# A change to a kernel

A Trainium2 kernel in raw Bass. Each change is traced through the code before it is run; then its result is given, and at the end why.

## The inputs

From the reference program:

~~~python
D_MODEL = 1024
BATCH = 1
SEQ = 256
DEPTH = 2
ATTN_WIDTH = D_MODEL // 2
HEAD_DIM = 64
N_ATTN_HEADS = ATTN_WIDTH // HEAD_DIM
DILATED_PATTERNS = ((128, 1), (512, 4), (2048, 16))
REL_BUCKETS = 32
REL_MAX_DISTANCE = 1024
SSM_WIDTH = D_MODEL - ATTN_WIDTH
SSM_GROUP = 16
SSM_GROUPS = SSM_WIDTH // SSM_GROUP
SSM_STATE = 64
STEP_MIN = 1e-3
STEP_MAX = 1e-1
PEER_HEADS = 8
PEER_KEYS = 128
PEER_EXPERTS = PEER_KEYS * PEER_KEYS
PEER_QUERY_DIM = 128
PEER_TOPK = 16
PEER_CHUNK = 128
EPS = 1e-6
NEG_INF = -1e30
kernel_name = "hybrid_dilated_attn_s5_peer_encoder"
_drawn_inputs = setup_inputs
def setup_inputs(seed: int = 0) -> dict:
    key = jax.random.key(seed)
    ks = jax.random.split(key, 24)
    f32 = jnp.float32
    def nrm(k, shape, scale):
        return jax.random.normal(k, shape, f32) * scale
    mix_in = 3 * ATTN_WIDTH + SSM_WIDTH
    ssm_shape = (DEPTH, 2, SSM_GROUPS, SSM_STATE)
    return {
        "x": nrm(ks[0], (BATCH, SEQ, D_MODEL), 1.0),
        "w_in": nrm(ks[1], (DEPTH, D_MODEL, mix_in), D_MODEL ** -0.5),
        "w_out": nrm(ks[2], (DEPTH, D_MODEL, D_MODEL), D_MODEL ** -0.5),
        "rel_bias": nrm(ks[3], (REL_BUCKETS, N_ATTN_HEADS), 0.5),
        "g_attn": 1.0 + nrm(ks[4], (DEPTH, ATTN_WIDTH), 0.05),
        "g_ssm": 1.0 + nrm(ks[5], (DEPTH, SSM_WIDTH), 0.05),
        "norm_mix": 1.0 + nrm(ks[6], (DEPTH, D_MODEL), 0.05),
        "norm_ffn": 1.0 + nrm(ks[7], (DEPTH, D_MODEL), 0.05),
        "lam_re": -0.5 + nrm(ks[8], ssm_shape, 0.01),
        "lam_im": math.pi * jnp.arange(SSM_STATE, dtype=f32) + nrm(ks[9], ssm_shape, 0.01),
        "log_step": jax.random.uniform(ks[10], (DEPTH, 2, SSM_GROUPS), f32,
                                       minval=math.log(STEP_MIN), maxval=math.log(STEP_MAX)),
        "b_re": nrm(ks[11], (DEPTH, 2, SSM_GROUPS, SSM_STATE, SSM_GROUP), (2 * SSM_GROUP) ** -0.5),
        "b_im": nrm(ks[12], (DEPTH, 2, SSM_GROUPS, SSM_STATE, SSM_GROUP), (2 * SSM_GROUP) ** -0.5),
        "c_re": nrm(ks[13], (DEPTH, 2, SSM_GROUPS, SSM_GROUP, SSM_STATE), (2 * SSM_STATE) ** -0.5),
        "c_im": nrm(ks[14], (DEPTH, 2, SSM_GROUPS, SSM_GROUP, SSM_STATE), (2 * SSM_STATE) ** -0.5),
        "d_skip": nrm(ks[15], (DEPTH, SSM_WIDTH), 1.0),
        "w_glu": nrm(ks[16], (DEPTH, SSM_WIDTH, 2 * SSM_WIDTH), SSM_WIDTH ** -0.5),
        "w_query": nrm(ks[17], (DEPTH, D_MODEL, PEER_HEADS * PEER_QUERY_DIM), D_MODEL ** -0.5),
        "sub_keys": nrm(ks[18], (DEPTH, 2, PEER_HEADS, PEER_KEYS, PEER_QUERY_DIM // 2),
                         (PEER_QUERY_DIM // 2) ** -0.5),
        "expert_u": nrm(ks[19], (DEPTH, PEER_EXPERTS, D_MODEL), D_MODEL ** -0.5),
        "expert_v": nrm(ks[20], (DEPTH, PEER_EXPERTS, D_MODEL), PEER_HEADS ** -0.5),
        "norm_final": 1.0 + nrm(ks[21], (D_MODEL,), 0.05),
    }
def setup_inputs(seed=0):
    import zlib
    import numpy as np
    out = dict(_drawn_inputs(seed))
    spreads = {}
    factors = {}
    for name, (base, spread) in spreads.items():
        noise = np.random.default_rng([zlib.crc32(name.encode()), seed]).standard_normal(out[name].shape)
        drawn = base * np.exp(spread * noise) if base else spread * noise
        out[name] = __import__('jax').numpy.asarray(drawn.astype(out[name].dtype))
    for name, factor in factors.items():
        out[name] = (out[name] * factor).astype(out[name].dtype)
    return out
~~~

## The kernel

This version passes the check below. Parts that the changes do not touch are left out, as marked.

~~~python
import concourse.bass as bass
from concourse import mybir
from contextlib import ExitStack
F32 = mybir.dt.float32
F32R = mybir.dt.float32r
U32 = mybir.dt.uint32
ALU = mybir.AluOpType
ACT = mybir.ActivationFunctionType
AX = mybir.AxisListType
P = 128
D = 1024
S = 256
DEPTH = 2
AW = 512
HD = 64
NH = 8
NQ = 4
DC = D // P
TT = S // P
NT = 8
# ... lines 21 to 25 left out
ROUND = 12582912.0
# ... lines 27 to 34 left out
TOEP = 2 * S
# ... lines 36 to 39 left out
SLOTS = 6
# ... lines 41 to 59 left out
def encoder(nc, x, w_in, w_out, w_glu, w_query, keys, expert_u, expert_v, rel_bias, gains,
            norm_final, ssm_par, ssm_b, ssm_c, consts, bucket_rows, out):
    ctx = ExitStack()
    with ctx:
        def sb(name, shape, dt=F32):
            return ctx.enter_context(nc.sbuf_tensor(name, shape, dt))
        def sem(name):
            return ctx.enter_context(nc.semaphore(name))
        cst = sb("cst", [P, NCONST])
        ident, antiident, iota = cst[:, 0:P], cst[:, P:2 * P], cst[:, 2 * P:3 * P]
        steps_ab = cst[:, 3 * P:3 * P + 32]
        iota16 = cst[:, 2 * P:2 * P + TOPK]
        gain = sb("gain", [P, 28])
        g_mix, g_ffn, g_cat, d_skip = gain[:, 0:8], gain[:, 8:16], gain[:, 16:24], gain[:, 24:28]
        tiny = sb("tiny", [P, 5])
        eps_c, half_pi_c, one_c, quarter_c, half_c = (tiny[:, i:i + 1] for i in range(5))
# ... lines 76 to 99 left out
        arena = sb("arena", [P, PK * S])
        gates = arena[:, :].rearrange("p (c t) -> p c t", t=S)
        at = [0]
        def take(words):
            at[0] += words
            assert at[0] <= PK * S
            return arena[:, at[0] - words:at[0]]
        xs_f = take(TT * D)
        xs = xs_f.rearrange("p (a n) -> p a n", a=TT)
        angle = take(NQ * NT * 32).rearrange("p (n j) -> p n j", j=32)
        par = take(3 * 32).rearrange("p (k n) -> p k n", k=3)
        sm = take(24 * 32).rearrange("p (k n) -> p k n", k=24)
        PAR_READ = -(-at[0] // S)
        c_low_f = take(3 * 2 * NT * 32)
        c_half = [f.rearrange("p (j n m) -> p j n m", j=3, n=2 * NT) for f in (c_low_f, side[:, :])]
        bias_at = at[0]
        bias_f = take(NH * 3 * P)
        bias = bias_f.rearrange("p (h n) -> p h n", h=NH)
# ... lines 118 to 121 left out
        raw_at = at[0]
# ... lines 123 to 126 left out
        attn_f = take(TT * AW)
        attn = attn_f.rearrange("p (a n) -> p a n", a=TT)
        C_RAW = NQ * NT * 2 * 32
        C_TMP = 2 * 2 * NT * 32
# ... lines 131 to 134 left out
        turn_f = take(SLOTS * 2 * S)
        state = turn_f.rearrange("p (s r t) -> p s r t", s=SLOTS, r=2)
        turn2 = take(2 * 2 * S).rearrange("p (s r t) -> p s r t", s=2, r=2)
# ... lines 138 to 144 left out
        w_out_sb = arena[:, big:big + DC * D].rearrange("p (k n) -> p k n", k=DC)
        xn = arena[:, big + DC * D:big + DC * D + TT * D].rearrange("p (a n) -> p a n", a=TT)
        GFIN_READ = -(-(at[0] + D) // S)
# ... lines 148 to 158 stand in the diff
        hT_f = take(DC * S)
        hT = hT_f.rearrange("p (k t) -> p k t", k=DC)
        mixn = hT_f.rearrange("p (a n) -> p a n", a=TT)
        wq_slot = [f.rearrange("p (k n) -> p k n", k=DC) for f in (attn_f, slots)]
        key_slot = v_sb
        at[0] = big
        assert big + DC * D + TT * D >= EARLY * S
        def again(words):
# ... lines 167 to 185 left out
        assert at[0] <= stat_end - 32
        xb = xs
        gfin = b_f[:, 0:D]
        rows_sb = sel_T[0:33, 0:2, :].rearrange("p k t -> p (k t)")
# ... lines 190 to 205 stand in the diff
            return sum(n % NT not in DVE_TILES for n in range(m))
        ps = ctx.enter_context(nc.psum_tensor("ps", [P, 8, 512], F32))
        toep_d = nc.dram_tensor("toep_scratch", [NH, TOEP], F32, kind="Internal")
# ... lines 209 to 215 stand in the diff
        s_toep_sb = sem("s_toep_sb")
        s_toep_d = sem("s_toep_d")
        s_gain = sem("s_gain")
        s_par = sem("s_par")
        s_bias = sem("s_bias")
        s_layer = sem("s_layer")
        s_xsum = sem("s_xsum")
        s_rms = sem("s_rms")
        s_rstd = sem("s_rstd")
        s_xn = sem("s_xn")
        s_tr = sem("s_tr")
        s_hT = sem("s_hT")
# ... lines 228 to 230 left out
        s_coef = sem("s_coef")
        s_w_free = sem("s_w_free")
        s_w_u = sem("s_w_u")
        s_w_qk = sem("s_w_qk")
# ... lines 235 to 240 stand in the diff
        s_v_sb = sem("s_v_sb")
        s_turns = sem("s_turns")
        s_turn_read = sem("s_turn_read")
        s_tab = sem("s_tab")
        s_c = sem("s_c")
        s_bu = sem("s_bu")
        s_pp = sem("s_pp")
# ... lines 248 to 314 left out
        def over(ap, n):
            return ap.unsqueeze(1).broadcast_to([ap.shape[0], n, ap.shape[1]])
        @block.sync
        def _(sp):
# ... lines 319 to 325 stand in the diff
            overlap = bass.AP(toep_d, 0, [[1, P], [TOEP, NH], [1, 3 * P]])
            def load_u(l, c, s):
# ... lines 328 to 336 left out
            def load_c(l, at_raw):
                sp.dma_start(arena[:, at_raw:at_raw + C_RAW].rearrange("p (q w) -> p q w", q=NQ),
                             ssm_c[bass.ds(l * NQ, NQ), :, :].rearrange("q p w -> p q w")).then_inc(s_c_ld, 16)
            def load_b(it, half):
                sp.wait_ge(s_bu, NT * it + 4 + 4 * half)
                n = NT * P
                sp.dma_start(b_f[:, half * n:(half + 1) * n],
                             ssm_b[bass.ds(it, 1), :, half * n:(half + 1) * n].rearrange("o p n -> (o p) n"))\
                    .then_inc(s_b_ld[half], 16)
            def first_load(l, part):
                if part == 0:
                    load_w(l * NQ, 3, 1, s_w_u)
                elif part == 1:
                    load_w(l * NQ, 0, 2, s_w_qk)
                elif part == 2:
                    load_w(l * NQ, 2, 1, s_w_v)
# ... lines 353 to 360 stand in the diff
            def layer(l, more):
                sp.wait_ge(s_layer, 1 + l)
                with sp.Fori(0, NQ - 1) as q:
# ... lines 364 to 430 left out
                sp.dma_start(h_raw, hT).then_inc(s_hraw, 16)
# ... lines 432 to 468 left out
                load_c(l + 1 if more else l, raw_at)
                with sp.Fori(0, (WIDE - WIDE_AHEAD - 2) // 2 - 1) as i:
                    late_loads(i + 1)
                for c in range(PK - WIDE_AHEAD, PK):
                    next_v(c, c % 2)
                if not more:
# ... lines 475 to 483 stand in the diff
            for a in range(TT):
                sp.wait_ge(s_fin, a + 1)
                sp.dma_start(out[a * P:(a + 1) * P, :], xn[:, a, :]).then_inc(s_out, 16)
# ... lines 487 to 495 stand in the diff
                for c in range(DC):
                    m = pe.transpose(ps[:, 2 * a + c // 4, (c % 4) * P:(c % 4 + 1) * P],
                                     src[:, a, c * P:(c + 1) * P], ident)
                    if c % 4 == 3:
                        m.then_inc(sem_done, 1)
# ... lines 501 to 509 stand in the diff
                def project(q, kind, lo, hi):
                    it = l * NQ + q
# ... lines 512 to 532 left out
                def b_pair(q, p):
                    it, half = l * NQ + q, p // 2
                    if p % 2 == 0:
                        pe.wait_ge(s_b_ld[half], 16 * (it + 1))
# ... lines 537 to 546 left out
                def c_product(q, n, j, src):
                    k, o = n % 4, n // 4 * S
                    kind, part = ((0, 0), (2, 1), (1, 1), (2, 0))[j]
                    return pe.matmul(ps[32 * k:32 * k + 32, 7, o:o + S], c_of(q, kind, n), src[:, part, :],
                                     start=(j == 0), stop=(j == 3))
                def c_pair(q, p):
                    it = l * NQ + q
                    if p == 0:
                        pe.wait_ge(s_ysum, 1 + it)
                        pe.wait_ge(s_c, 2 * l + q // 2 + 1)
# ... lines 557 to 613 left out
                def attention(q, s, late):
                    if (s, late) == (0, True):
                        if q == 0:
                            pe.wait_ge(s_bias, 16 * (l + 1))
# ... lines 618 to 631 left out
                pe.wait_ge(s_hT, (2 * l + 1) * 4)
# ... lines 633 to 707 left out
                def first_query(a):
                    pe.wait_ge(s_hT, (2 * l + 1) * 4 + 2 * a + 2)
# ... lines 710 to 842 left out
                with pe.Fori(0, (WIDE - WIDE_AHEAD) // 4) as i:
                    for j in range(4):
                        c = i * 4 + j + WIDE_AT
                        down(c, j % 2)
                        pe.wait_ge(s_pre_late, l * WIDE + i * 4 + j + 1)
# ... lines 848 to 853 stand in the diff
            AHEAD_HALF = (0, 1, 0, 1, 0, 1, 0, 1)
            def fenced(func=ACT.Copy):
                act.activation(fence[0:1, 0:1], fence[0:1, 1:2], func)
            def table_of(func):
                act.drain()
                act.activation(fence[0:1, 0:1], fence[0:1, 1:2], func)
            def step_sizes(l):
                act.wait_ge(s_par, 16 * (l + 1))
                act.activation(sm[:, 0, :], par[:, 2, :], ACT.Exp).then_inc(s_p1, 1)
            def step_powers(l):
                act.wait_ge(s_p2, l + 1)
                act.activation(sm[:, 3, :], sm[:, 2, :], ACT.Exp)
                act.activation(sm[:, 9, :], sm[:, 7, :], ACT.Sin, scale=TWO_PI_BELOW)
                act.activation(sm[:, 8, :], sm[:, 7, :], ACT.Abs)
                act.drain()
                act.activation(sm[:, 10, :], sm[:, 8, :], ACT.Sin, scale=-TWO_PI_BELOW, bias=half_pi_c)\
# ... lines 870 to 891 stand in the diff
                    both = tab[:, :, tiles, :].rearrange("p s n t -> p s (n t)")
# ... lines 893 to 898 left out
                    act.activation(both[:, 0, :], ps[:, TURN_BANK, :], ACT.Abs, bias=quarter_c).then_inc(s_turn_read, 1)
# ... lines 900 to 902 left out
                    act.activation(both, both, ACT.Sin, scale=-TWO_PI_BELOW, bias=half_pi_c).then_inc(s_tab, 1)
# ... lines 904 to 910 left out
                def copy_qk(q):
                    act.wait_ge(s_proj, 3 + 3 * (l * NQ + q) + 2)
                    act.activation(qT, ps[:, 1, 0:S], ACT.Copy, scale=HD ** -0.5)
                    act.activation(kT, ps[:, 1, S:2 * S], ACT.Copy).then_inc(s_qk_sb, 1)
# ... lines 915 to 919 left out
                def exps(q, head):
                    act.wait_ge(s_max, (l * NQ + q) * 2 + head + 1)
                    for a in range(TT):
                        s = 2 * head + a
                        m = act.activation(probs[:, s, :], ps[:, SCORE_BANK[head], a * S:(a + 1) * S], ACT.Exp,
                                           bias=stat[:, 8 + s:9 + s], accum_out=stat[:, 12 + s:13 + s])
# ... lines 926 to 930 left out
                def gelu_y(q):
# ... lines 932 to 934 left out
                    act.activation(yT[:, q, :], ysum[:, 1, :], ACT.Gelu).then_inc(s_yT, 1)
                angles(0)
                copy_u(0)
                angles(1)
# ... lines 939 to 945 stand in the diff
                    if more:
# ... lines 947 to 966 left out
                act.activation(stat[:, 20:22], stat[:, 16:18], ACT.Sqrt, bias=eps_c, scale=1.0 / AW)\
                    .then_inc(s_rms, 1)
# ... lines 969 to 978 left out
                act.activation(stat[:, 22:24], stat[:, 18:20], ACT.Sqrt, bias=eps_c, scale=1.0 / AW)\
                    .then_inc(s_rms, 1)
                def high_u(c, s, nth):
                    act.wait_ge(s_u_ld[s], 16 * (l * U_LD[s] + WIDE_LD[s] + nth + 1))
                    act.wait_ge(s_u_mm, 2 + l * PK + c - 1)
                    act.activation(u_hl[s][:, 0, :, :], u_raw[s][:, :, :], ACT.Copy).then_inc(s_u_hi, 1)
                def high_early(c, k, nth, free=True):
# ... lines 986 to 991 left out
                    act.activation(early_hl[k][:, 0, :, :], early_raw[k].rearrange("p (k n) -> p k n", k=DC),
                                   ACT.Copy).then_inc(s_u_hi, 1)
# ... lines 994 to 997 left out
                for a in range(TT):
# ... lines 999 to 1001 left out
                    act.activation(stat[:, 2 + a:3 + a], stat[:, a:a + 1], ACT.Sqrt, bias=eps_c,
                                   scale=1.0 / D).then_inc(s_rms, 1)
                    act.wait_ge(s_hT, (2 * l + 1) * 4 + 2 * a + 2)
                    act.activation(h_hl[:, 0, :, a * P:(a + 1) * P], hT[:, :, a * P:(a + 1) * P], ACT.Copy)\
                        .then_inc(s_hhi, 1)
                def high_v(c, s, raw, signal, nth):
                    act.wait_ge(signal, 16 * nth)
                    act.wait_ge(s_v_mm, 2 + l * PK + c - 1)
                    act.activation(v_hl[s][:, 0, :], raw, ACT.Copy).then_inc(s_v_hi, 1)
# ... lines 1011 to 1023 left out
                def copy_q(h, bank=6):
                    act.wait_ge(s_q, l * PH + h + 1)
                    act.activation(qh, ps[:, bank, 0:S], ACT.Copy).then_inc(s_qh, 1)
# ... lines 1027 to 1055 left out
                act.activation(sel_T[:, 2, :], ps[:, 3, 0:S], ACT.Copy).then_inc(s_selT, 1)
# ... lines 1057 to 1076 left out
                for t in range(N_BATCH):
# ... lines 1078 to 1084 left out
                    act.activation(gates[:, EARLY:PK, t * HOT:(t + 1) * HOT],
                                   ps[:, t % GATE_BANKS, :].rearrange("p (t c) -> p c t", c=PK)[:, EARLY:PK, :],
                                   ACT.Copy).then_inc(s_gates, 1)
# ... lines 1088 to 1115 left out
                with act.Fori(0, (WIDE - WIDE_AHEAD) // 4) as i:
# ... lines 1117 to 1120 left out
                for j in range(WIDE_AHEAD):
                    n = WIDE - WIDE_AHEAD + j
# ... lines 1123 to 1137 stand in the diff
            dve.memset(fence[:, :], 0.0)
            dve.memset(eps_c, EPS)
# ... lines 1140 to 1150 left out
            dve.sem_inc(s_xsum, TT)
# ... lines 1152 to 1157 left out
            def tt(o, a, b, op):
                return dve.tensor_tensor(o, a, b, op)
# ... lines 1160 to 1168 stand in the diff
                tt(sig, lr, step, ALU.mult)
                dve.drain()
                dve.tensor_scalar(turns, theta, INV_TWO_PI, None, ALU.mult)
                dve.drain()
                dve.tensor_scalar(whole, turns, ROUND, ROUND, ALU.add, ALU.subtract)
                dve.drain()
                dve.scalar_tensor_tensor(theta, whole, -TWO_PI_A, theta, ALU.mult, ALU.add)
                dve.drain()
                dve.scalar_tensor_tensor(theta, whole, -TWO_PI_B, theta, ALU.mult, ALU.add)
                dve.drain()
                dve.tensor_scalar(sm[:, 6, :], theta, INV_TWO_PI, None, ALU.mult)
                dve.drain()
# ... lines 1181 to 1243 stand in the diff
                    dve.drain()
                    dve.tensor_scalar(xn[:, a, :], xs[:, a, :], stat[:, 4 + a:5 + a], None, ALU.mult)\
                        .then_inc(s_xn, 1)
                def gained(dst, a, g, transposed, count, done):
                    for j in range(2):
                        dve.wait_ge(transposed, count + 2 * a + j + 1)
# ... lines 1250 to 1260 stand in the diff
                    shape = [P, 2, 16, 16]
                    a_part = some[:, :, 0:16].unsqueeze(3).broadcast_to(shape)
                    if g < FIRST_PAIRS:
                        b_some = some[:, :, 16:32]
                    else:
                        o = n_all + (g - FIRST_PAIRS) * 32
                        b_some = ps[:, MAG_BANK, o:o + 32].rearrange("p (n b) -> p n b", n=2)
                    b_part = b_some.unsqueeze(2).broadcast_to(shape)
# ... lines 1269 to 1275 left out
                def turn_in(q, n):
# ... lines 1277 to 1285 left out
                    if n in DVE_TILES:
# ... lines 1287 to 1289 left out
                        tt(z[:, 1, :], z[:, 1, :], bu[:, 0, :], ALU.subtract).then_inc(s_pp, 1)
                    else:
# ... lines 1292 to 1294 left out
                        tt(turn2[:, s, :, :], bu, two(0, n), ALU.mult).then_inc(s_pp, 1)
                def scan(q, n):
# ... lines 1297 to 1303 left out
                    for r in range(2):
                        dve.tensor_tensor_scan(z[:, r, :], r_all, z[:, r, :], 0.0,
                                               ALU.mult, ALU.add).then_inc(s_state, 1)
# ... lines 1307 to 1320 left out
                def y_sum(q):
                    it = l * NQ + q
                    dve.wait_ge(s_y, SLOTS + (it + 1) * NT)
                    dve.scalar_tensor_tensor(ysum[:, 0, :], u_all[:, q, 0, :], d_skip[:, q:q + 1], ps[:, 7, 0:S],
                                             ALU.mult, ALU.add)
                    dve.drain()
                    dve.wait_ge(s_yT, 1 + it)
                    tt(ysum[:, 1, :], ysum[:, 0, :], ps[:, 7, S:2 * S][:, ::-1], ALU.add).then_inc(s_ysum, 1)
# ... lines 1329 to 1346 stand in the diff
                        y_sum(q - 1)
                    scan(q, 2 * s)
# ... lines 1349 to 1358 left out
                dve.wait_ge(s_rms, 6 * l + 3)
# ... lines 1360 to 1365 left out
                def mixed(a, j, bank):
                    dve.wait_ge(s_mixtr, 4 * l + 2 * j + a + 1)
                    tt(mixT[:, 4 * j:4 * j + 4, a * P:(a + 1) * P], ps[:, bank, :].rearrange("p (c t) -> p c t", c=4),
                       g_cat[:, 4 * j:4 * j + 4].unsqueeze(2).broadcast_to([P, 4, P]), ALU.mult).then_inc(s_mixT, 1)
# ... lines 1370 to 1372 left out
                def add_x(a, half):
                    dve.wait_ge(s_wo, 4 * l + 2 * a + half + 1)
# ... lines 1375 to 1387 left out
                dve.wait_ge(s_rms, 6 * l + 4)
# ... lines 1389 to 1500 left out
                def weights_early(c, s):
# ... lines 1502 to 1505 left out
                    tt(w_hl[s][:, 1, :], g, w_hl[s][:, 0, :].bitcast(F32), ALU.subtract).then_inc(s_wt, 1)
# ... lines 1507 to 1528 left out
                def pre_wide(n, s, bank):
                    dve.wait_ge(s_wt, l * PK + WIDE_AT + n - 1)
                    dve.wait_ge(s_u_mm, 2 + l * PK + WIDE_AT + n + 1)
                    dve.tensor_reduce(act_w[:, s, :], ps[:, bank, :].rearrange("p (r t) -> p t r", r=2), AX.X, ALU.add)                        .then_inc(s_pre_late, 1)
                for j in range(AHEAD):
# ... lines 1534 to 1536 left out
                        low_u(WIDE_AT + j // 2, j // 2 % 2)
                    if j >= AHEAD - 2:
# ... lines 1539 to 1545 stand in the diff
                    weights(c, j % 2)
# ... lines 1547 to 1549 left out
                with dve.Fori(0, ANGLES_AT) as i:
# ... lines 1551 to 1562 left out
                dve.wait_ge(s_c, 2 * (l + 2))
                for a in range(TT):
# ... lines 1565 to 1568 left out
                    for half in range(2):
                        o = xs[:, a, half * 512:(half + 1) * 512]
                        m = tt(o, o, ps[:, 2 * a + half, :], ALU.add)
                        if half and a + 1 < TT:
                            m.then_inc(s_xsum, 1)
                m.then_inc(s_xsum, 1)
                dve.wait_ge(s_xsum, (l + 2) * TT)
                dve.memset(fence[:, 2:3], 0.0).then_inc(s_layer, 1)
            dve.wait_ge(s_gfin, 16)
            for a in range(TT):
                dve.wait_ge(s_rms, 6 * DEPTH + a + 1)
                dve.reciprocal(stat[:, 4 + a:5 + a], stat[:, 2 + a:3 + a])
                dve.drain()
                dve.scalar_tensor_tensor(xn[:, a, :], xs[:, a, :], stat[:, 4 + a:5 + a], gfin,
                                         ALU.mult, ALU.mult).then_inc(s_fin, 1)
        @block.gpsimd
        def _(pool):
            def tt(o, a, b, op):
                return pool.tensor_tensor(o, a, b, op)
            def low_early(l, c, k):
# ... lines 1589 to 1618 stand in the diff
                    tt(z[:, 0, :], z[:, 0, :], turn2[:, s, 1, :], ALU.add)
                    tt(z[:, 1, :], z[:, 1, :], turn2[:, s, 0, :], ALU.subtract).then_inc(s_drive, 1)
                def turn_out(q, n):
# ... lines 1622 to 1624 left out
                    tt(outc[n % 4], state[:, (q * NT + n) % SLOTS, :, :], over(tab[:, 1, n, :], 2), ALU.mult)\
# ... lines 1626 to 1632 left out
                pool.wait_ge(s_toep_d, 16)
                for g in range(NQ * PAIRS):
                    q, s = divmod(g, PAIRS)
                    if g + 1 < NQ * PAIRS:
                        for n in range((g + 1) % PAIRS * 2, (g + 1) % PAIRS * 2 + 2):
                            if n not in DVE_TILES:
# ... lines 1639 to 1644 stand in the diff
                for j in range(FREE_AHEAD):
                    low_early(l, EARLY + j, j)
                pool.wait_ge(s_selT, l + 1)
                for t in range(N_BATCH):
                    pool.wait_ge(s_hot1, l * N_BATCH + t + 1)
                    tt(hot1[t % BATCHES], hot1[t % BATCHES], sel_T[:, 2, t * HOT:(t + 1) * HOT].unsqueeze(2)
# ... lines 1651 to 1657 stand in the diff
    import concourse.bacc as bacc
    from concourse.bass_utils import run_bass_kernel_spmd
    f32 = np.float32
    L = DEPTH
    def lay(a, shape, perm, to):
        return np.ascontiguousarray(np.asarray(a).reshape(shape).transpose(perm).reshape(to))
    def columns(a, n):
        return np.asarray(a).reshape(L, n, P).transpose(0, 2, 1)
# ... lines 1666 to 1670 left out
    a_u = lay(expert_u, (L, PK, PK, DC, P), (0, 1, 4, 3, 2), (L * PK, P, DC * P))
    a_v = lay(expert_v, (L, PK, PK, D), (0, 1, 2, 3), (L * PK, PK, D))
    a_gain = np.ascontiguousarray(np.concatenate(
        [columns(norm_mix, 8), columns(norm_ffn, 8), columns(g_attn, 4), columns(g_ssm, 4),
         columns(d_skip, 4)], axis=2))
    def per_state(a):
        return np.asarray(a).reshape(L, 2, NQ, 4, 2, 64).transpose(0, 4, 5, 2, 1, 3).reshape(L, P, 32)
# ... lines 1678 to 1691 stand in the diff
    a_const[:, 0:P] = np.eye(P)
    a_const[:, P:2 * P] = np.eye(P)[::-1]
    a_const[:, 2 * P:3 * P] = np.arange(P)
    a_const[:, 3 * P:3 * P + 16] = 16 * np.arange(16)
    a_const[:, 3 * P + 16:] = np.arange(16)
    delta = np.arange(TOEP) - (S - 1)
    n = np.abs(delta)
# ... lines 1699 to 1719 left out
~~~

## The check

Each version is built for the chip and then run in the instruction-level simulator with its race detector on. The run must end, and the outputs must be finite and agree with the reference within bounds. A version can fail by a data race, a semaphore race, a deadlock, NaN or inf, wrong values, a read of memory that it has not written, or a refusal by the build. The simulator fills memory that was never written with NaN and refuses most reads of bytes that still belong to an earlier tile. The race detector takes semaphore waits and drains, with what follows from them, as order. Queue order serves between TensorE's matmuls and transposes, except in the row-tile case below; on another engine it does not order a compute instruction's write after an earlier compute instruction's read, whatever the distance. It also counts as data races, when nothing orders them, two engines on one PSUM bank and 32-partition quadrant, reads included; two matmuls from different row tiles of one tiling mode into one bank and quadrant; and two Pool instructions in which different Q7 cores both read or both write the same 16 partitions, the cores being counted from each operand's start partition. A wait on an engine's compute instruction covers its earlier compute instructions. Most reads of SBUF or PSUM bytes last written under another tensor's name are refused, padding included.

## Change 1, to the kernel above

~~~diff
--- before.py
+++ after.py
@@ -148,11 +148,12 @@
         b_f = take(NT * 2 * P)
         b_sb = b_f.rearrange("p (n r m) -> p n r m", n=NT, r=2)
         mixT = b_f.rearrange("p (k t) -> p k t", k=DC)
-        first_c = at[0]
         probs_f = take(4 * S)
+        c_raw_first = probs_f.rearrange("p (q r n m) -> p q r n m", q=2, r=2, n=NT)
         probs = probs_f.rearrange("p (s t) -> p s t", s=4)
         pT = take(2 * S).rearrange("p (s a t) -> p s a t", s=2, a=TT)
-        yT = take(4 * S).rearrange("p (k t) -> p k t", k=4)
+        yT_f = take(4 * S)
+        yT = yT_f.rearrange("p (k t) -> p k t", k=4)
         ysum = take(2 * S).rearrange("p (s t) -> p s t", s=2)
         stat = take(32)
         stat_end = at[0]
@@ -190,16 +191,16 @@
         rel_sb = sel_T[0:33, 2, 0:NH]
         toep_sb = act_w[0:NH, :, :].rearrange("p k t -> p (k t)")
         def c_raw_at(o):
-            return arena[:, o:o + C_RAW].rearrange("p (n r m) -> p n r m", n=NQ * NT, r=2)
+            return arena[:, o:o + C_RAW].rearrange("p (q r n m) -> p q r n m", q=NQ, r=2, n=NT)
         def c_tmp_at(o):
-            return arena[:, o:o + C_TMP].rearrange("p (j n m) -> p j n m", j=2, n=2 * NT)
+            return arena[:, o:o + C_TMP]
         def c_of(q, kind, n):
             return c_half[q // 2][:, kind, q % 2 * NT + n, :]
         SCORE_BANK = (2, 4)
         MAG_BANK = 3
         WIDE_BANK = (6, 7, 4, 5)
         TURN_BANK = 0
-        FIRST_PAIRS = 3
+        FIRST_PAIRS = 4
         DVE_TILES = (1, 3, 5)
         POOL_TILES = NQ * (NT - len(DVE_TILES))
         def pool_drives(m):
@@ -209,7 +210,7 @@
         x_d = nc.dram_tensor("x_scratch", [P, TT * D], F32, kind="Internal")
         s_const = sem("s_const")
         s_memset = sem("s_memset")
-        s_xin = sem("s_xin")
+        s_xin = [sem(f"s_xin{a}") for a in range(TT)]
         s_rel = sem("s_rel")
         s_relones = sem("s_relones")
         s_toep_mm = sem("s_toep_mm")
@@ -235,6 +236,7 @@
         s_w_v = sem("s_w_v")
         s_b_ld = [sem(f"s_b_ld{i}") for i in range(2)]
         s_c_ld = sem("s_c_ld")
+        s_c_late = sem("s_c_late")
         s_proj = sem("s_proj")
         s_u_sb = sem("s_u_sb")
         s_qk_sb = sem("s_qk_sb")
@@ -319,7 +321,8 @@
             sp.dma_start(par, ssm_par[0:1, :, :, :].rearrange("o p k n -> (o p) k n")).then_inc(s_par, 16)
             sp.dma_start(cst[:, :], consts).then_inc(s_const, 16)
             for a in range(TT):
-                sp.dma_start(xs[:, a, :], x[a * P:(a + 1) * P, :]).then_inc(s_xin, 16)
+                sp.dma_start(xs[:, a, :], x[a * P:(a + 1) * P, :]).then_inc(s_xin[a], 16)
+            sp.dma_start(gain[:, :], gains[0:1, :, :].rearrange("o p n -> (o p) n")).then_inc(s_gain, 16)
             sp.wait_ge(s_relones, 1)
             sp.dma_start(rel_sb[0:32, :], rel_bias).then_inc(s_rel, 16)
             sp.dma_start(rows_sb, bucket_rows).then_inc(s_rel, 16)
@@ -353,8 +356,10 @@
                 else:
                     sp.dma_start(gain[:, :], gains[bass.ds(l, 1), :, :].rearrange("o p n -> (o p) n"))\
                         .then_inc(s_gain, 16)
-                    sp.wait_ge(s_toep_d, 16)
-                    sp.dma_start(bias, overlap).then_inc(s_bias, 16)
+                    load_bias()
+            def load_bias():
+                sp.wait_ge(s_toep_d, 16)
+                sp.dma_start(bias, overlap).then_inc(s_bias, 16)
             def load_par(l):
                 sp.dma_start(par, ssm_par[bass.ds(l, 1), :, :, :].rearrange("o p k n -> (o p) k n"))\
                     .then_inc(s_par, 16)
@@ -475,9 +480,16 @@
                     sp.wait_ge(s_wt, l * PK + GFIN_READ)
                     sp.dma_start(gfin, norm_final.partition_broadcast(P)).then_inc(s_gfin, 16)
             first_load(0, 0)
-            load_c(0, first_c)
-            for part in range(1, 4):
-                first_load(0, part)
+            sp.dma_start(c_raw_first.rearrange("p q r n m -> p q (r n m)"),
+                         ssm_c[0:2, :, :].rearrange("q p w -> p q w")).then_inc(s_c_ld, 16)
+            first_load(0, 1)
+            first_load(0, 2)
+            sp.wait_ge(s_toep_mm, 1)
+            for q in range(2, NQ):
+                sp.dma_start(c_half[1][:, 0:2, (q - 2) * NT:(q - 1) * NT, :].rearrange("p r n m -> p r (n m)"),
+                             ssm_c[q:q + 1, :, :].rearrange("o p w -> (o p) w").rearrange("p (r w) -> p r w", r=2))\
+                    .then_inc(s_c_late, 16)
+            load_bias()
             with sp.Fori(0, DEPTH - 1) as l:
                 layer(l, True)
             layer(DEPTH - 1, False)
@@ -487,9 +499,6 @@
             sp.wait_ge(s_out, 16 * TT)
         @block.tensor
         def _(pe):
-            pe.wait_ge(s_const, 16)
-            pe.wait_ge(s_rel, 32)
-            pe.matmul(ps[0:NH, 0, :], rel_sb, rows_sb, start=True, stop=True).then_inc(s_toep_mm, 1)
             AHEAD_BANK = (6, 6, 7, 7, 4, 4, 5, 5)
             AHEAD_HALF = (0, 1, 0, 1, 0, 1, 0, 1)
             def transposes(src, a, sem_done):
@@ -501,9 +510,11 @@
             def keep_busy(n, bank):
                 for _ in range(n):
                     pe.matmul(ps[:, bank, 0:S], ident, cst[:, 0:S], start=True, stop=True)
+            pe.wait_ge(s_const, 16)
+            keep_busy(8, 7)
+            pe.wait_ge(s_rel, 32)
+            pe.matmul(ps[0:NH, 4, :], rel_sb, rows_sb, start=True, stop=True).then_inc(s_toep_mm, 1)
             with pe.Fori(0, DEPTH) as l:
-                pe.wait_ge(s_toep_sb, 1)
-                keep_busy(10, 7)
                 for a in range(TT):
                     pe.wait_ge(s_xn, 4 * l + a + 1)
                     transposes(xn, a, s_tr)
@@ -848,6 +859,7 @@
                         up_wide(c + WIDE_AHEAD, early_hl[j % 2], AHEAD_BANK[2 * j])
                 for c in range(PK - WIDE_AHEAD, PK):
                     down(c, c % 2, last=(c == PK - 1))
+                keep_busy(10, 7)
         @block.scalar
         def _(act):
             AHEAD_BANK = (6, 6, 7, 7, 4, 4, 5, 5)
@@ -870,22 +882,25 @@
                     .then_inc(s_p3, 1)
             act.wait_ge(s_memset, 1)
             step_sizes(0)
+            def squares(src, n, j, scratch):
+                return act.activation(scratch[:, 0:n], src, ACT.Square, accum_out=stat[:, j:j + 1])
+            def row_norm(a):
+                squares(xs[:, a, :], D, a, turn_f)
+                act.drain()
+                act.activation(stat[:, 2 + a:3 + a], stat[:, a:a + 1], ACT.Sqrt, bias=eps_c,
+                               scale=1.0 / D).then_inc(s_rms, 1)
+            table_of(ACT.Sqrt)
+            for a in range(TT):
+                act.drain()
+                act.wait_ge(s_xin[a], 16)
+                row_norm(a)
+            act.drain()
             step_powers(0)
             act.wait_ge(s_toep_mm, 1)
-            act.activation(toep_sb, ps[0:NH, 0, :], ACT.Copy).then_inc(s_toep_sb, 1)
+            act.activation(toep_sb, ps[0:NH, 4, :], ACT.Copy).then_inc(s_toep_sb, 1)
             act.wait_ge(s_toep_sb, 1)
             act.dma_start(toep_d.ap(), toep_sb).then_inc(s_toep_d, 16)
-            def squares(src, n, j, scratch):
-                return act.activation(scratch[:, 0:n], src, ACT.Square, accum_out=stat[:, j:j + 1])
             with act.Fori(0, DEPTH) as l:
-                table_of(ACT.Sqrt)
-                for a in range(TT):
-                    act.wait_ge(s_xsum, l * TT + a + 1)
-                    act.wait_ge(s_xin, 16 * (a + 1))
-                    squares(xs[:, a, :], D, a, turn_f)
-                    act.drain()
-                    act.activation(stat[:, 2 + a:3 + a], stat[:, a:a + 1], ACT.Sqrt, bias=eps_c,
-                                   scale=1.0 / D).then_inc(s_rms, 1)
                 table_of(ACT.Sin)
                 def angles(g):
                     tiles = slice(g % PAIRS * 2, g % PAIRS * 2 + 2)
@@ -939,7 +954,7 @@
                 angles(2)
                 copy_qk(0)
                 copy_v(0)
-                act.wait_ge(s_c, 2 * (l + 1))
+                act.wait_ge(s_c, 2 * l + 1)
                 for q in range(NQ):
                     more = q + 1 < NQ
                     angles(q * PAIRS + 3)
@@ -1123,15 +1138,11 @@
                     late_v(WIDE_AT + n, j % 2, AHEAD // 2 + n // 2)
                     if j < 2:
                         gelu_wide(n + 2, j % 2)
-            table_of(ACT.Sqrt)
-            for a in range(TT):
-                act.wait_ge(s_xsum, DEPTH * TT + a + 1)
-                if a:
+                table_of(ACT.Sqrt)
+                for a in range(TT):
                     act.drain()
-                squares(xs[:, a, :], D, a, turn_f)
-                act.drain()
-                act.activation(stat[:, 2 + a:3 + a], stat[:, a:a + 1], ACT.Sqrt, bias=eps_c,
-                               scale=1.0 / D).then_inc(s_rms, 1)
+                    act.wait_ge(s_xsum, (l + 1) * TT + a + 1)
+                    row_norm(a)
         @block.vector
         def _(dve):
             dve.memset(rel_sb, 1.0).then_inc(s_relones, 1)
@@ -1160,9 +1171,6 @@
             lr, li, step = par[:, 0, :], par[:, 1, :], sm[:, 0, :]
             theta, sig, mag, turns, whole, phi = (sm[:, i, :] for i in (1, 2, 3, 4, 5, 7))
             n_all = NQ * NT
-            def wide(i):
-                return sm[:, i, :].unsqueeze(2).broadcast_to([P, n_all, 32])
-            ab = over(steps_ab, n_all)
             def step_angles(l):
                 dve.wait_ge(s_p1, l + 1)
                 tt(theta, li, step, ALU.mult)
@@ -1181,63 +1189,67 @@
                 dve.tensor_scalar(sm[:, 6, :], sm[:, 6, :], 0.5, -0.5, ALU.min, ALU.max)
                 dve.drain()
                 dve.tensor_copy(phi, sm[:, 6, :]).then_inc(s_p2, 1)
-            part_turns = turn2[:, :, :, :].rearrange("p s r t -> p (s r t)").rearrange("p (n j) -> p n j", j=32)
-            def fine_angles(part):
+            turns_f = turn2[:, :, :, :].rearrange("p s r t -> p (s r t)").rearrange("p (n j) -> p n j", j=32)
+            every, first, others = slice(0, n_all), slice(0, NT), slice(NT, n_all)
+            def fine_angles(part, tiles=every):
+                n = tiles.stop - tiles.start
+                some, part_turns, ab = angle[:, tiles, :], turns_f[:, tiles, :], over(steps_ab, n)
+                def wide(i):
+                    return sm[:, i, tiles].unsqueeze(2).broadcast_to([P, n, 32])
                 dve.drain()
                 if part == 0:
                     dve.tensor_scalar(sm[:, 11, :], sm[:, 6, :], GRID14, GRID14, ALU.add, ALU.subtract)
                     dve.drain()
                     tt(sm[:, 12, :], sm[:, 6, :], sm[:, 11, :], ALU.subtract)
                 if part == 1:
-                    tt(angle, wide(11), ab, ALU.mult)
+                    tt(some, wide(11), ab, ALU.mult)
                 if part in (2, 6):
-                    dve.tensor_scalar(part_turns, angle, ROUND, ROUND, ALU.add, ALU.subtract)
+                    dve.tensor_scalar(part_turns, some, ROUND, ROUND, ALU.add, ALU.subtract)
                 if part in (3, 7):
-                    tt(angle, angle, part_turns, ALU.subtract)
+                    tt(some, some, part_turns, ALU.subtract)
                 if part == 4:
                     tt(part_turns, wide(12), ab, ALU.mult)
                 if part == 5:
-                    tt(angle, angle, part_turns, ALU.add)
+                    tt(some, some, part_turns, ALU.add)
             sin, cos = sm[:, 9, :], sm[:, 10, :]
-            re, im, den, tmp = (sm[:, i, :] for i in (13, 14, 15, 16))
-            f_re, f_im, nf_re, nf_im = (sm[:, i, :] for i in (17, 18, 19, 20))
+            re, im, den, tmp, re_by, im_by = (sm[:, i, :] for i in (13, 14, 15, 16, 21, 22))
+            f_re, f_im, nf_re, nf_im, cross = (sm[:, i, :] for i in (17, 18, 19, 20, 23))
+            def divisors(l):
+                dve.wait_ge(s_par, 16 * (l + 1))
+                tt(den, lr, lr, ALU.mult)
+                tt(tmp, li, li, ALU.mult)
+                dve.drain()
+                tt(den, den, tmp, ALU.add)
+                dve.drain()
+                dve.reciprocal(den, den)
+                dve.drain()
+                tt(re_by, lr, den, ALU.mult)
+                tt(im_by, li, den, ALU.mult)
             def coefficients(l, part):
+                dve.drain()
                 if part == 0:
-                    dve.drain()
                     dve.wait_ge(s_p3, l + 1)
                     tt(re, mag, cos, ALU.mult)
                     tt(im, mag, sin, ALU.mult)
-                    tt(den, lr, lr, ALU.mult)
-                    tt(tmp, li, li, ALU.mult)
                     dve.drain()
                     dve.tensor_scalar(re, re, -1.0, None, ALU.add)
-                    tt(den, den, tmp, ALU.add)
                 if part == 1:
-                    dve.drain()
-                    dve.reciprocal(den, den)
-                    tt(f_re, re, lr, ALU.mult)
-                    tt(tmp, im, li, ALU.mult)
+                    tt(f_re, re, re_by, ALU.mult)
+                    tt(tmp, im, im_by, ALU.mult)
+                    tt(cross, im, re_by, ALU.mult)
+                    tt(den, re, im_by, ALU.mult)
                     dve.drain()
                     tt(f_re, f_re, tmp, ALU.add)
-                    tt(f_im, im, lr, ALU.mult)
-                    dve.drain()
-                    tt(tmp, re, li, ALU.mult)
-                if part == 2:
-                    dve.drain()
-                    tt(f_im, f_im, tmp, ALU.subtract)
-                    tt(f_re, f_re, den, ALU.mult)
-                    dve.drain()
-                    tt(f_im, f_im, den, ALU.mult)
-                    dve.tensor_scalar(nf_re, f_re, -1.0, None, ALU.mult)
-                    dve.drain()
-                    dve.tensor_scalar(nf_im, f_im, -1.0, None, ALU.mult).then_inc(s_coef, 1)
+                    tt(f_im, cross, den, ALU.subtract)
+                    tt(nf_im, den, cross, ALU.subtract)
+                    dve.drain()
+                    dve.tensor_scalar(nf_re, f_re, -1.0, None, ALU.mult).then_inc(s_coef, 1)
+            divisors(0)
             dve.wait_ge(s_const, 16)
             step_angles(0)
-            for part in range(8):
-                fine_angles(part)
-            for part in range(3):
-                coefficients(0, part)
-            with dve.Fori(0, DEPTH) as l:
+            fine_angles(0)
+            fine_angles(1, first)
+            for l in range(DEPTH):
                 def normed(a, count):
                     dve.wait_ge(s_rms, count)
                     dve.reciprocal(stat[:, 4 + a:5 + a], stat[:, 2 + a:3 + a])
@@ -1250,11 +1262,19 @@
                         tt(dst[:, 4 * j:4 * j + 4, a * P:(a + 1) * P],
                            ps[:, 2 * a + j, :].rearrange("p (c t) -> p c t", c=4),
                            g[:, 4 * j:4 * j + 4].unsqueeze(2).broadcast_to([P, 4, P]), ALU.mult).then_inc(done, 1)
-                for a in range(TT):
-                    normed(a, 6 * l + a + 1)
+                def first_angles(parts, tiles):
+                    if l == 0:
+                        for part in parts:
+                            fine_angles(part, tiles)
+                normed(0, 6 * l + 1)
+                first_angles((2,), first)
+                normed(1, 6 * l + 2)
+                first_angles((3, 4), first)
                 dve.wait_ge(s_gain, 16 * (l + 1))
-                for a in range(TT):
-                    gained(hT, a, g_mix, s_tr, 8 * l, s_hT)
+                gained(hT, 0, g_mix, s_tr, 8 * l, s_hT)
+                first_angles((5,), first)
+                gained(hT, 1, g_mix, s_tr, 8 * l, s_hT)
+                first_angles((6, 7), first)
                 def block_turns(g):
                     q, p = divmod(g, PAIRS)
                     some = angle[:, q * NT + 2 * p:q * NT + 2 * p + 2, :]
@@ -1329,18 +1349,26 @@
                 dve.wait_ge(s_tr, 8 * l + 4)
                 dve.memset(fence[:, 2:3], 0.0)
                 block_turns(0)
+                if l == 0:
+                    coefficients(0, 0)
+                    coefficients(0, 1)
                 block_turns(1)
                 dve.wait_ge(s_p3, l + 1)
                 dve.tensor_copy(ps[:, MAG_BANK, 0:n_all], mag)
+                first_angles((1,), others)
                 turn_in(0, 0)
                 turn_in(0, 1)
                 block_turns(2)
+                first_angles((2, 3), others)
                 for g in range(NQ * PAIRS):
                     q, s = divmod(g, PAIRS)
                     if g + 1 < NQ * PAIRS:
                         for j in range(2):
                             turn_in((g + 1) // PAIRS, (g + 1) % PAIRS * 2 + j)
                     if g == 0:
+                        first_angles((4, 5, 6, 7), others)
+                    if g == 1:
+                        dve.drain()
                         dve.tensor_copy(ps[:, MAG_BANK, n_all:n_all + (NQ * NT - 2 * FIRST_PAIRS) * 16]
                                         .rearrange("p (n b) -> p n b", b=16), angle[:, 2 * FIRST_PAIRS:, 16:32])
                     if q and s == 1:
@@ -1539,7 +1567,9 @@
                         pre_wide(j - AHEAD + 2, j % 2, WIDE_BANK[j - AHEAD + 2])
                     if j == 1:
                         step_angles(l + 1)
-                    if j in (5, 6, 7):
+                    if j == 3:
+                        divisors(l + 1)
+                    if j in (5, 6):
                         coefficients(l + 1, j - 5)
                 def late_block(i, j):
                     c = i * 4 + j + WIDE_AT
@@ -1589,30 +1619,40 @@
                 pool.wait_ge(s_u_hi, l * SPLIT + c + 1)
                 tt(early_hl[k][:, 1, :, :], early_raw[k].rearrange("p (k n) -> p k n", k=DC),
                    early_hl[k][:, 0, :, :].bitcast(F32), ALU.subtract).then_inc(s_u_lo, 1)
-            def c_terms(l, raw, tmp):
+            def c_ready(l):
                 pool.wait_ge(s_coef, l + 1)
                 pool.wait_ge(s_c_ld, 16 * (l + 1))
                 tt(fence[:, 3:4], fence[:, 4:5], fence[:, 4:5], ALU.add)
-                for half in range(2):
-                    tiles = slice(half * 2 * NT, (half + 1) * 2 * NT)
-                    def f(i):
-                        return sm[:, i, tiles].unsqueeze(2).broadcast_to([P, 2 * NT, 32])
-                    cre, cim, c = raw[:, tiles, 0, :], raw[:, tiles, 1, :], c_half[half]
-                    pool.drain()
-                    tt(tmp[:, 0, :, :], cre, f(17), ALU.mult)
-                    tt(tmp[:, 1, :, :], cim, f(18), ALU.mult)
-                    pool.drain()
-                    tt(c[:, 0, :, :], tmp[:, 0, :, :], tmp[:, 1, :, :], ALU.subtract)
-                    tt(c[:, 1, :, :], tmp[:, 1, :, :], tmp[:, 0, :, :], ALU.subtract)
-                    pool.drain()
-                    tt(tmp[:, 0, :, :], cre, f(20), ALU.mult)
-                    tt(tmp[:, 1, :, :], cim, f(19), ALU.mult)
-                    pool.drain()
-                    tt(c[:, 2, :, :], tmp[:, 0, :, :], tmp[:, 1, :, :], ALU.add).then_inc(s_c, 1)
+            def c_terms(q, nq, part, cre, cim, words):
+                n = nq * NT
+                tmp = words[:, 0:2 * n * 32].rearrange("p (j q n m) -> p j q n m", j=2, q=nq, n=NT)
+                c = c_half[q // 2][:, :, q % 2 * NT:q % 2 * NT + n, :].rearrange("p j (q n) m -> p j q n m", q=nq)
+                def f(i):
+                    return sm[:, i, q * NT:q * NT + n].rearrange("p (q n) -> p q n", q=nq).unsqueeze(3)\
+                        .broadcast_to([P, nq, NT, 32])
+                pool.drain()
+                if part == 0:
+                    tt(tmp[:, 0, :, :, :], cre, f(20), ALU.mult)
+                    tt(tmp[:, 1, :, :, :], cim, f(19), ALU.mult)
+                if part == 1:
+                    tt(c[:, 2, :, :, :], tmp[:, 0, :, :, :], tmp[:, 1, :, :, :], ALU.add)
+                if part == 2:
+                    tt(tmp[:, 0, :, :, :], cre, f(17), ALU.mult)
+                    tt(tmp[:, 1, :, :, :], cim, f(18), ALU.mult)
+                if part == 3:
+                    tt(c[:, 0, :, :, :], tmp[:, 0, :, :, :], tmp[:, 1, :, :, :], ALU.subtract)
+                    m = tt(c[:, 1, :, :, :], tmp[:, 1, :, :, :], tmp[:, 0, :, :, :], ALU.subtract)
+                    if q + nq in (2, NQ):
+                        m.then_inc(s_c, 1)
+            def c_terms_late(q, part):
+                raw = c_half[1][:, :, (q - 2) * NT:(q - 1) * NT, :].rearrange("p j (q n) m -> p j q n m", q=1)
+                c_terms(q, 1, part, raw[:, 0, :, :, :], raw[:, 1, :, :, :], yT_f[:, 2 * S:4 * S])
             pool.wait_ge(s_memset, 1)
             pool.wait_ge(s_toep_mm, 1)
-            c_terms(0, c_raw_at(first_c), c_tmp_at(first_c + C_RAW))
-            with pool.Fori(0, DEPTH) as l:
+            c_ready(0)
+            for part in range(4):
+                c_terms(0, 2, part, c_raw_first[:, :, 0, :, :], c_raw_first[:, :, 1, :, :], yT_f)
+            for l in range(DEPTH):
                 def drives(q, n):
                     s, it, z = n % 2, l * NQ + q, state[:, (q * NT + n) % SLOTS, :, :]
                     pool.wait_ge(s_pp, 2 + it * NT + n + 1)
@@ -1639,6 +1679,10 @@
                                 drives((g + 1) // PAIRS, n)
                     for j in range(2):
                         turn_out(q, 2 * s + j)
+                    if l == 0 and g == 0:
+                        pool.wait_ge(s_c_late, 32)
+                    if l == 0 and g < 8:
+                        c_terms_late(2 + g // 4, g % 4)
                 with pool.Fori(0, EARLY_LD) as i:
                     for k in range(4):
                         low_early(l, i * 4 + k, k)
@@ -1651,7 +1695,11 @@
                        .broadcast_to([P, HOT, PK]), ALU.mult).then_inc(s_gated, 1)
                 pool.drain()
                 pool.wait_ge(s_wt, l * PK + TMP_READ)
-                c_terms(l + 1, c_raw_at(raw_at), c_tmp_at(raw_at + 4 * S + TT * P + TT * AW))
+                c_ready(l + 1)
+                raw, words = c_raw_at(raw_at), c_tmp_at(raw_at + 4 * S + TT * P + TT * AW)
+                for q in range(0, NQ, 2):
+                    for part in range(4):
+                        c_terms(q, 2, part, raw[:, q:q + 2, 0, :, :], raw[:, q:q + 2, 1, :, :], words)
 def kernel(x, w_in, w_out, rel_bias, g_attn, g_ssm, norm_mix, norm_ffn, lam_re, lam_im, log_step,
            b_re, b_im, c_re, c_im, d_skip, w_glu, w_query, sub_keys, expert_u, expert_v, norm_final):
     import numpy as np
@@ -1678,14 +1726,14 @@
     steps = np.broadcast_to(np.asarray(log_step)[..., None], (L, 2, 32, 64))
     a_par = np.ascontiguousarray(np.stack([per_state(lam_re), per_state(lam_im), per_state(steps)], axis=2))
     a_b = np.zeros((L, NQ, 4, 2, 16, 2, 4, 2, 2, 64), f32)
-    a_c = np.zeros((L, NQ, 2, 64, 2, 4, 2, 2, 16), f32)
+    a_c = np.zeros((L, NQ, 2, 64, 2, 2, 4, 2, 16), f32)
     for r, (b, c) in enumerate(((b_re, c_re), (b_im, c_im))):
         b = np.asarray(b).reshape(L, 2, NQ, 4, 2, 64, 16)
         c = np.asarray(c).reshape(L, 2, NQ, 4, 2, 16, 64)
         for k in range(4):
             for g in range(2):
                 a_b[:, :, k, g, :, :, k, r, g, :] = b[:, :, :, k, g].transpose(0, 2, 4, 1, 3)
-                a_c[:, :, g, :, :, k, r, g, :] = c[:, :, :, k, g].transpose(0, 2, 4, 1, 3)
+                a_c[:, :, g, :, r, :, k, g, :] = c[:, :, :, k, g].transpose(0, 2, 4, 1, 3)
     a_b = a_b.reshape(L * NQ, P, NT * 2 * P)
     a_c = a_c.reshape(L * NQ, P, NT * 2 * 32)
     a_const = np.zeros((P, NCONST), f32)
~~~

### Trace

1. The hunks, in order.
 - `first_c` goes. `c_raw_first` views `probs_f` and `yT_f` is named.
 - `c_raw_at` and `c_tmp_at` get new shapes, and `FIRST_PAIRS` goes from 3 to 4.
 - `s_xin` becomes two semaphores, and `s_c_late` is new.
 - Sync: `gain` is loaded early and `load_bias` is split off. C for q 0,1 goes to `probs_f`, and C for q 2,3 goes to `c_half[1]`.
 - Tensor: the Toeplitz matmul moves to bank 4 and `keep_busy` moves.
 - Scalar: `row_norm` runs before the loop and at each layer's end. The `s_c` wait is lowered by one.
 - Vector: `turns_f` views `turn2`, and `fine_angles` takes tiles. `divisors` and a shorter `coefficients` are new. The layer loop is unrolled, with pieces of `fine_angles` spread through layer 0.
 - Pool: `c_terms` is cut into parts, and the second half runs inside the g loop.
 - Host: `a_c` has r before the tile axes.

2. Does `c_raw_first` fit? q=2, r=2, n=8 and m=32 give 1024 words, and `probs_f` has 4*256 = 1024. The temporary for nq=2 is 2*16*32 = 1024 words, which is all of `yT_f`. The late one is 2*8*32 = 512 words, which is `yT_f[:, 512:1024]`. Sizes close.

3. Does the host layout match? `a_c` is (L, NQ, g, 64, r, dir, k, g, 16). Per row this is r, then n=(dir,k), then m=(g,16). The assignment `a_c[:, :, g, :, r, :, k, g, :]` leaves L, NQ, 64, dir, 16, the same remaining axes as before. The view "p (q r n m)" agrees.

4. Counts.
 - `s_gain` is 16 from the early load, and `first_load(0, 3)` is no longer called, so 16*(l+1) holds at l=0.
 - `s_bias` gets 16 from `load_bias()`.
 - `s_c` is raised when `q + nq in (2, NQ)`. In layer 0 that is q=0,nq=2 (2), then the late q=3 (4); q=2 gives 3 and no increment. The total is 2. In the closing call, q=0 gives 2 and q=2 gives 4, so again 2.
 - `s_c_late` gets two loads, 32, and its single wait is for 32, the full total.

5. Does the Scalar reorder deadlock or miscount? It waits `s_xin[a]` at 16, then `s_p2`. The loads need nothing, and `step_angles(0)` needs only `s_p1`, `s_par` and `s_const`. `s_rms` is raised twice before layer 0, and at the end of layer l it reaches 6(l+1)+2. The waits `6 * l + a + 1` and `6 * DEPTH + a + 1` fit. The `s_xsum` wait `(l + 1) * TT + a + 1` at layer end is the old next-layer value. The write of `turn_f` comes before the `s_rms` that `normed` waits on, so the later state writes follow it. No cycle appears.

6. `divisors(l + 1)` runs at j == 3, after `step_angles(l + 1)` at j == 1 with its drains. It writes sm rows 15, 16, 21 and 22 of 24, and waits on `s_par`. `coefficients` begins with a drain and reads `re_by` and `im_by`. The signs hold: f_im = im*re_by - re*im_by, and nf_im is its negative. `den` is overwritten by re*im_by only after `reciprocal` and both products have been drained.

7. Bank 3 with `FIRST_PAIRS` = 4: 32 + (32-8)*16 = 416 columns, within 512. The copy of `angle[:, 8:, 16:32]` is made at g == 1, after the g == 0 parts 4 to 7 and a drain. Where `block_turns(3)` and later ones are called is left out. The starting calls 0, 1, 2 suggest g+3, which would suit the move, but this stays unseen.

8. Where does the spread-out `fine_angles` put its whole turns? `turns_f` is all of `turn2`, viewed as n=32 by j=32, so tile n occupies words 32n to 32n+31. `others` is tiles 8 to 31, words 256 to 1023. `turn2` is "p (s r t)" with s=2, r=2, t=256. Hence `turn2[:, 0, 1, :]` is words 256-511, and `turn2[:, 1, :, :]` is words 512-1023. The scratch covers three quarters of `turn2`.

9. Is `turn2` live then? In layer 0 Vector runs `first_angles((1,), others)`, `turn_in(0, 0)`, `turn_in(0, 1)`, `block_turns(2)`, `first_angles((2, 3), others)`. Tile 0 is not in `DVE_TILES = (1, 3, 5)`, so its last step is `tt(turn2[:, s, :, :], bu, two(0, n), ALU.mult).then_inc(s_pp, 1)`. With s = n % 2 = 0 (as `drives` spells out), words 0-511 are handed to Pool.

10. Pool's `drives(0, 0)` waits for `s_pp`, then runs `tt(z[:, 0, :], z[:, 0, :], turn2[:, s, 1, :], ALU.add)`, which reads words 256-511. Only its last instruction raises `s_drive`. Vector's part 2 is `dve.tensor_scalar(part_turns, some, ROUND, ROUND, ...)`, a write of words 256-1023. Its one guard is `dve.drain()`, which empties Vector and says nothing about Pool.

11. Could another wait order them? `turn_in(0, 1)` is a Vector tile and makes its own additions. `block_turns(2)` writes turns for Scalar, whose printed part answers with `s_turn_read`. The printed Scalar lines up to there (`angles`, `copy_u`) show no wait on a drive. Some lines of `turn_in` and `block_turns` are left out, but neither has a printed need for tile 0's drive at this point. The scan that needs it, `scan(0, 0)`, comes only in the g loop, after part 2. Pool moreover first does ten tensor operations of `c_terms(0, 2, part, ...)`, so it may well read late and take whole turns in place of the product.

12. The same occurs at g = 0. The printed loop calls `turn_in(0, 2)` and `turn_in(0, 3)`. Tile 2 puts its product in `turn2[:, 0]`, then `first_angles((4, 5, 6, 7), others)` runs at once. Part 4, `tt(part_turns, wide(12), ab, ALU.mult)`, writes words 256-1023 before `scan(q, 2 * s)` for tile 0, and tile 2's scan belongs to g = 1. Pool's read of words 256-511 in `drives(0, 2)` has no printed order against it. Two separate places show the same overlap.

13. Were those writes safe earlier? Before the change all eight layer-0 parts ran ahead of any `turn_in`, and the next layer's ran in the late blocks, after the drives. The `first` pieces (words 0-255) still precede `turn_in(0, 0)`. Only the `others` pieces meet live data.

14. The remaining places, briefly. Late C: kind 2 is written first, then `tmp` takes raw kinds 0 and 1, and part 3 overwrites them after a drain. The late temporary lies in `yT` q 2 and 3; its last use is at g = 7, and it precedes the second `s_c` that q=2's C products need. The bank 4 Toeplitz read by Scalar comes well before its later work. Nothing worse appears there.

15. Weighing: the certain fault is Vector's scratch write into words of `turn2` that Pool reads for tiles 0 and 2 in layer 0, with no printed semaphore between. The race detector should meet it before any output is compared; wrong values would be its consequence. The forecast is a data race on SBUF, reserving a little for an unseen wait.

Verdict before the run: it fails with a data race (chance of passing: 9 in 100).

### Result

The version failed with a data race.

~~~text
RaceCondition: Single-core race (core 0)
WRITE(arena) without proper synchronization with prior op READ(arena) which is Pool instruction #14, but this WRITE is only synchronized with Pool instructions through #4.
Prior Instruction I-9036 :  PL TensorTensor wait:S[s_pp]>=3 out=[dt.float32@arena_set+19040:[[32768, 128], [1, 256]]] in=[dt.float32@arena_set+19040:[[32768, 128], [1, 256]], dt.float32@arena_set+22368:[[32768, 128], [1, 256]]] op=AluOpType.add 
Current Instruction I-6318 : DVE TensorScalarPtr out=[dt.float32@arena_set+22368:[[32768, 128], [1, 768]]] in=[dt.float32@arena_set+2304:[[32768, 128], [1, 768]], 12582912, 12582912] op0=AluOpType.add reverse0=False op1=AluOpType.subtract reverse1=False apply_transpose=False is_tensor_scalar_addr=False is_scalar_tensor_tensor=False is_tensor_tensor_scan=False negate_second_output=False 
~~~

## Trying a fix

Steps 8 to 10 found this. I-6318 is Vector part 2 for `others`, writing 768 words at arena_set+22368, `turn2` word 256; Pool #14, I-9036, the first addition of `drives(0, 0)`, reads those bytes, while Vector has synchronized with Pool only through #4. Step 12's repeat at g == 0 needs the same cure.

~~~diff
--- before.py
+++ after.py
@@ -1356,9 +1356,9 @@
                 dve.wait_ge(s_p3, l + 1)
                 dve.tensor_copy(ps[:, MAG_BANK, 0:n_all], mag)
-                first_angles((1,), others)
+                first_angles(range(1, 8), others)
+                dve.drain()
                 turn_in(0, 0)
                 turn_in(0, 1)
                 block_turns(2)
-                first_angles((2, 3), others)
                 for g in range(NQ * PAIRS):
                     q, s = divmod(g, PAIRS)
@@ -1366,6 +1366,4 @@
                         for j in range(2):
                             turn_in((g + 1) // PAIRS, (g + 1) % PAIRS * 2 + j)
-                    if g == 0:
-                        first_angles((4, 5, 6, 7), others)
                     if g == 1:
                         dve.drain()
~~~

All scratch use for `others` now precedes `turn_in(0, 0)`, so no product for Pool lies in `turn2` yet, and the added drain orders part 7's reads before the first product. No count or space changes; the angles are ready before the g == 1 copy, and the first tiles still run ahead. The risk is another fault that this race hid, in the late C terms, the bank 3 copy or left-out lines. Chance of passing: 76 in 100.

The patched version passed the check.

The patched version passed in the simulator; it was not run on a chip. The patch cures the fault: parts 1 to 7 for `others` and a drain stand before `turn_in(0, 0)`. It gives up the interleaving of those parts with the turn-ins and the g == 0 trip, while the `first` pieces stay spread. The second place, at g == 0, moved in the same patch, so no run tested it or the added drain alone.

## Why change 1 failed

The deciding rule comes from the message and agrees with the Trainium skill's big-picture page: engines run in parallel, and unsynchronized access to the same memory is a real hazard. `dve.drain()` empties only Vector.

Before the change, all eight layer-0 parts ran ahead of the layer loop, and so before the first `turn_in`. On a chip Pool could add whole turns instead of the product; how often is not run.

The trace in hindsight. The forecast was right, and by the real cause. Steps 8 to 10 decided it.

Step 11 is false in "ten tensor operations of `c_terms(0, 2, part, ...)`": the four parts hold 2+1+2+2 = 7, and the `fence` addition in `c_ready` makes 8. The finding does not lean on it.

Step 11 also rested on left-out lines of `turn_in` and `block_turns`; the message settles that no wait there covers the first overlap. Step 7's g+3 was a guess from three calls. Step 12's second overlap, tile 2 against part 4, was never reported by itself, and the patched version removes it by the same move. Its pass also leaves the doubts weighed in steps 4, 5, 7 and 14 without a failure in the simulator.

To carry over. When a computation is moved to a later place, check each scratch buffer it borrows against what another engine may still read or write there; a drain on one engine does not wait for another engine's access.
